# A change to a kernel

A Trainium2 kernel in raw Bass. Each change is traced through the code before it is run; then its result is given, and at the end why.

## The inputs

From the reference program:

~~~python
D_MODEL = 2048
BATCH = 1
SEQ = 512
DEPTH = 1
DEC_BATCH = 8
DEC_SEQ = 1
PAST_LEN = 4096
PAGE_SIZE = 128
ATT_HD = 64
ATT_HEADS_PER_GROUP = 8
DIL_PAIRS = ((128, 1), (512, 4), (2048, 16))
N_DIL = len(DIL_PAIRS)
ATT_WIDTH = N_DIL * ATT_HEADS_PER_GROUP * ATT_HD
QBLK = 128
CHUNK = 128
GM_HEADS = 4
GM_HD = 128
GM_WIDTH = GM_HEADS * GM_HD
MIX_WIDTH = ATT_WIDTH + GM_WIDTH
IN_WIDTH = 3 * ATT_WIDTH + 2 * GM_WIDTH
N_KEYS = 128
N_EXPERTS = N_KEYS * N_KEYS
PEER_HEADS = 8
PEER_DKEY = 256
PEER_TOPK = 16
PEER_TOK_BLOCK = 128
EPS = 1e-6
kernel_name = "hybrid_dilattn_gmlp_peer_decoder_step"
_drawn_inputs = setup_inputs
def setup_inputs(seed: int = 0) -> dict:
    key = jax.random.key(seed)
    ks = jax.random.split(key, 22)
    D = D_MODEL
    def nrm(k, shape, s):
        return jax.random.normal(k, shape, jnp.float32) * s
    nbuf = [min(w, PAST_LEN) for w, _ in DIL_PAIRS]
    return {
        "x_prompt": nrm(ks[0], (BATCH, SEQ, D), 1.0),
        "x_sample": nrm(ks[1], (DEC_BATCH, DEC_SEQ, D), 1.0),
        "c_prompt": nrm(ks[2], (BATCH, D), 1.0),
        "c_sample": nrm(ks[3], (DEC_BATCH, D), 1.0),
        "cache_kv_dil1": nrm(ks[4], (DEPTH, DEC_BATCH, nbuf[0], 2, ATT_HEADS_PER_GROUP, ATT_HD), 1.0),
        "cache_kv_dil4": nrm(ks[5], (DEPTH, DEC_BATCH, nbuf[1], 2, ATT_HEADS_PER_GROUP, ATT_HD), 1.0),
        "cache_kv_dil16": nrm(ks[6], (DEPTH, DEC_BATCH, nbuf[2], 2, ATT_HEADS_PER_GROUP, ATT_HD), 1.0),
        "w_ada": nrm(ks[7], (DEPTH, D, 6 * D), 0.5 * D ** -0.5),
        "b_ada": nrm(ks[8], (DEPTH, 6 * D), 0.02),
        "norm_g": 1.0 + nrm(ks[9], (DEPTH, 4, D), 0.05),
        "w_in": nrm(ks[10], (DEPTH, D, IN_WIDTH), D ** -0.5),
        "gm_ln_g": 1.0 + nrm(ks[11], (DEPTH, GM_HEADS, GM_HD), 0.05),
        "gm_ln_b": nrm(ks[12], (DEPTH, GM_HEADS, GM_HD), 0.02),
        "w_s": nrm(ks[13], (DEPTH, GM_HEADS, CHUNK, CHUNK), CHUNK ** -0.5),
        "b_s": 1.0 + nrm(ks[14], (DEPTH, GM_HEADS, CHUNK), 0.1),
        "w_out": nrm(ks[15], (DEPTH, MIX_WIDTH, D), MIX_WIDTH ** -0.5),
        "w_q": nrm(ks[16], (DEPTH, D, PEER_HEADS * PEER_DKEY), D ** -0.5),
        "sub_keys": nrm(ks[17], (DEPTH, 2, N_KEYS, PEER_DKEY // 2), (PEER_DKEY // 2) ** -0.5),
        "expert_u": nrm(ks[18], (DEPTH, N_EXPERTS, D), D ** -0.5),
        "expert_v": nrm(ks[19], (DEPTH, N_EXPERTS, D), 1.0),
    }
def setup_inputs(seed=0):
    import zlib
    import numpy as np
    out = dict(_drawn_inputs(seed))
    spreads = {}
    factors = {'gm_ln_b': 2.871}
    for name, (base, spread) in spreads.items():
        noise = np.random.default_rng([zlib.crc32(name.encode()), seed]).standard_normal(out[name].shape)
        drawn = base * np.exp(spread * noise) if base else spread * noise
        out[name] = __import__('jax').numpy.asarray(drawn.astype(out[name].dtype))
    for name, factor in factors.items():
        out[name] = (out[name] * factor).astype(out[name].dtype)
    return out
~~~

## The kernel

This version passes the check below. Parts that the changes do not touch are left out, as marked.

~~~python
from contextlib import ExitStack
import numpy as np
import concourse.bass as bass
from concourse import mybir
ALU = mybir.AluOpType
ACT = mybir.ActivationFunctionType
F32 = mybir.dt.float32
U32 = mybir.dt.uint32
AX_X = mybir.AxisListType.X
ds = bass.ds
P = 128
D = 2048
KD = D // P
# ... lines 14 to 16 left out
TOK = SEQ + NS
# ... lines 18 to 24 left out
WIN = 3 * ATT + 2 * GM
# ... lines 26 to 29 left out
CK = 256
R = 4
# ... lines 32 to 56 left out
class Chain:
    def __init__(self, eng, sem, base=0):
        self.eng, self.sem, self.base, self.n = eng, sem, base, 0
    def link(self, ins):
        ins.then_inc(self.sem, 1)
        self.n += 1
        self.eng.wait_ge(self.sem, self.base + self.n)
def repeat(eng, count, body):
    body(0)
    if count > 1:
        with eng.Fori(1, count) as i:
            body(i)
# ... lines 69 to 75 left out
def identity(nc, pool, ident, made):
    nc.gpsimd.memset(ident[:], 0.0).then_inc(made, 1)
    pool.wait_ge(made, 1)
    nc.gpsimd.affine_select(out=ident[:], in_=ident[:], compare_op=ALU.not_equal, fill=1.0, base=0,
                            pattern=[[-1, P]], channel_multiplier=1).then_inc(made, 1)
def modulation_stage(nc, ident, ident_made, c_prompt, c_sample, w_ada, b_ada, norm_g, mods_d):
    N = 512
    CHUNKS = 6 * D // N
    w_view = w_ada[0].rearrange("(k p) n -> p k n", p=P)
    b_row = b_ada[0:1, :]
    with Stage(nc, "ada") as m:
        cond = m.sb("cond", [ROWS, D])
        act_c = m.sb("act_c", [ROWS, D])
# ... lines 89 to 91 left out
        gains = m.sb("gains", [ROWS, 4, D])
        mods = m.sb("mods", [ROWS, 6, D])
# ... lines 94 to 102 left out
        folded, stored = m.sem("folded"), m.sem("stored")
        block = m.block()
        @block.sync
        def _(sp):
# ... lines 107 to 114 left out
            repeat(sp, CHUNKS // 2, chunk_pair)
            sp.wait_ge(folded, 4)
            sp.dma_start(mods_d.rearrange("r s n -> r (s n)"), mods_flat).then_inc(stored, 16)
            sp.wait_ge(stored, 16)
# ... lines 119 to 128 left out
        def _(pe):
# ... lines 130 to 143 left out
            repeat(pe, CHUNKS // 2, chunk_pair)
        @block.vector
        def _(dve):
            dve.wait_ge(turned, 1)
            nc.vector.tensor_copy(condT[:], psT[:]).then_inc(condT_ready, 1)
            def chunk_pair(i):
                for j in range(2):
                    dve.wait_ge(chunk_done[j], i + 1)
                    dve.wait_ge(bias_in[j], 16 * i + 16)
                    nc.vector.tensor_tensor(mods_flat[:, ds((2 * i + j) * N, N)], acc[j][0:ROWS, :], bias[:, j],
                                            ALU.add).then_inc(biased[j], 1)
            repeat(dve, CHUNKS // 2, chunk_pair)
            dve.wait_ge(g_in, 16)
            for j in range(2):
                dve.wait_ge(biased[j], CHUNKS // 2)
            for scale, g in ((SC1, 0), (SC2, 2)):
                nc.vector.scalar_tensor_tensor(mods[:, scale], mods[:, scale], 1.0, gains[:, g], ALU.add,
# ... lines 161 to 169 left out
def turn(nc, pe, src, n, psT, ident, psT_free, turned, done):
    for q in range(4):
        if done + q >= 3:
            pe.wait_ge(psT_free, done + q - 2)
        for b in range(4):
            k = 4 * q + b
            last = nc.tensor.transpose(psT[:, (done + q) % 3, b, 0:n], src[0:n, k * P:(k + 1) * P], ident[0:n, 0:n])
        last.then_inc(turned, 1)
def width(tiles):
    return sum(n for _, n, _ in tiles)
def rows_of(tiles, prompt, sample):
    return [prompt[at:at + n, :] if at < SEQ else sample for at, n, _ in tiles]
class TurnedProduct:
    def __init__(self, m, nc, ident, tiles, hT, w):
        self.nc, self.ident, self.tiles, self.hT, self.w, self.W = nc, ident, tiles, hT, w, width(tiles)
# ... lines 185 to 200 left out
    def turn_back(self, pe, c, b):
        pe.wait_ge(self.copied[b], c + 1)
        after(pe, self.used[b], c)
        for t, (_, n, col) in enumerate(self.tiles):
# ... lines 205 to 211 left out
    def place(self, dve, c, place_of):
        for b in range(2):
            dve.wait_ge(self.turned[b], c + 1)
            for t, (_, n, _) in enumerate(self.tiles):
# ... lines 216 to 220 left out
def projection_stage(nc, name, tiles, ident, x_prompt, x_sample, mods_d, w_in, proj_d, slots=None, scores_d=None):
    CHUNKS = WIN // CK
    NTL = len(tiles)
    w_view = w_in[0].rearrange("(k p) n -> p k n", p=P)
    x_rows = rows_of(tiles, x_prompt[0], x_sample.rearrange("b s d -> (b s) d"))
    proj_rows = rows_of(tiles, proj_d, proj_d[SEQ:TOK, :])
    with Stage(nc, name) as m:
        x = m.sb("x", [P, 2, D])
        sq = m.sb("sq", [P, D])
        kinds = [P, NS] if tiles[-1][1] == NS else [P]
        scale = [m.sb(f"scale{n}", [n, D]) for n in kinds]
        shift = [m.sb(f"shift{n}", [n, D]) for n in kinds]
        stat = m.sb("stat", [P, 3, NTL])
        eps = m.sb("eps", [P, 1])
        hT = m.sb("hT", [P, KD, width(tiles)])
        w = m.sb("w", [P, 2, KD, CK])
        out = m.sb("out", [P, 2, NTL, CK])
        psT = m.ps("psT", [P, 3, 4, P])
        product = TurnedProduct(m, nc, ident, tiles, hT, w) if len(kinds) == 2 else None
        acc = [] if product else [m.ps(f"acc{t}", [P, 512]) for t in range(NTL)]
        mod_in, eps_set, squared, rooted, inverse, scaled, shifted, turned, psT_free = (m.sem(s) for s in (
            "mod_in", "eps_set", "squared", "rooted", "inverse", "scaled", "shifted", "turned", "psT_free"))
        x_in, w_ready, acc_full, out_full, stored = (m.pair(s) for s in ("x_in", "w_ready", "acc_full", "out_full", "stored"))
# ... lines 244 to 249 left out
        def _(sp):
            for t, (at, n, _) in enumerate(tiles):
                if t >= 2:
                    sp.wait_ge(turned, 4 * (t - 1))
                sp.dma_start(x[0:n, t % 2], x_rows[t]).then_inc(x_in[t % 2], 16)
# ... lines 255 to 257 left out
            def load(j, c):
                sp.dma_start(w[:, j], w_view[:, :, ds(c * CK, CK)]).then_inc(w_ready[j], 16)
            def store(j, i):
                if product:
                    product.wait_for(sp, product.used, 2 * i + j + 1)
                else:
                    sp.wait_ge(out_full[j], NTL * i + NTL)
                for t, (at, n, _) in enumerate(tiles):
                    sp.dma_start(proj_rows[t][:, ds((2 * i + j) * CK, CK)], out[0:n, j, t]).then_inc(stored[j], 16)
            load(0, 0)
            load(1, 1)
            if slots:
                sp.dma_start(scores[:].rearrange("p s k -> p (s k)"), scores_d[0:P, :]).then_inc(scores_in, 16)
                sp.dma_start(slots.h2[:], slots.h2_d[0:P, :]).then_inc(slots.h2_in, 16)
            with sp.Fori(0, CHUNKS // 2 - 1) as i:
                for j in range(2):
                    if product:
                        product.wait_for(sp, product.full, 2 * i + j + 1)
                    else:
                        sp.wait_ge(acc_full[j], NTL * i + NTL)
                    load(j, 2 * i + j + 2)
                    store(j, i)
            for j in range(2):
                store(j, CHUNKS // 2 - 1)
            for j in range(2):
                sp.wait_ge(stored[j], 16 * NTL * CHUNKS // 2)
        @block.gpsimd
        def _(pool):
# ... lines 286 to 289 left out
            with pool.Fori(0, PH) as i:
                pool.wait_ge(picker.done, i + 1)
                slots.gather_round(pool, 0, i)
            with pool.Fori(PH, CHUNKS // 2 + 1) as i:
                slots.gather_round(pool, 0, i)
        @block.scalar
        def _(act):
            act.wait_ge(eps_set, 1)
            for t, (at, n, c) in enumerate(tiles):
                act.wait_ge(x_in[t % 2], 16 * (t // 2 + 1))
# ... lines 300 to 304 left out
                nc.scalar.activation(stat[0:n, 1, t:t + 1], stat[0:n, 0, t:t + 1], ACT.Sqrt, bias=eps[0:n, :],
                                     scale=1.0 / D).then_inc(rooted, 1)
# ... lines 307 to 310 left out
            def chunk_pair(i):
                for j in range(2):
# ... lines 313 to 315 left out
                    if slots:
                        for k in range(R // 2):
                            slots.weigh(act, i, R // 2 * j + k)
                    after(act, stored[j], 16 * NTL * i)
                    for t, (at, n, _) in enumerate(tiles):
                        act.wait_ge(acc_full[j], NTL * i + t + 1)
                        nc.scalar.copy(out[0:n, j, t], acc[t][0:n, 0:CK]).then_inc(out_full[j], 1)
            def picking_pair(i):
                picker.exponentials(act, i + 1)
                act.wait_ge(picker.done, i + 1)
                chunk_pair(i)
            if slots:
                picker.exponentials(act, 0)
                repeat(act, PH - 1, picking_pair)
                act.wait_ge(picker.done, PH)
                with act.Fori(PH - 1, CHUNKS // 2) as i:
                    chunk_pair(i)
            else:
                repeat(act, CHUNKS // 2, chunk_pair)
        @block.vector
        def _(dve):
            for t, (at, n, _) in enumerate(tiles):
# ... lines 338 to 347 left out
                nc.vector.tensor_tensor(xt, xt, shift[s][0:n, :], ALU.add).then_inc(shifted, 1)
            def chunk_pair(i):
                for j in range(2):
                    after(dve, stored[j], 16 * NTL * i)
                    product.place(dve, 2 * i + j, lambda t, b: out[0:tiles[t][1], j, t, b * P:(b + 1) * P])
            if product:
                repeat(dve, CHUNKS // 2, chunk_pair)
# ... lines 355 to 368 left out
            with dve.Fori(0, PH - 1) as i:
                pick(i + 1)
                slots.sum_round(dve, i)
            with dve.Fori(PH - 1, CHUNKS // 2) as i:
                slots.sum_round(dve, i)
        @block.tensor
        def _(pe):
            for t, (at, n, _) in enumerate(tiles):
                pe.wait_ge(shifted, t + 1)
                turn(nc, pe, x[:, t % 2], n, psT, ident, psT_free, turned, 4 * t)
            pe.wait_ge(psT_free, 4 * NTL)
            def chunk_pair(i):
                for j in range(2):
# ... lines 382 to 385 left out
                    after(pe, out_full[1 - j], NTL * (i + j))
                    for t, (at, n, c) in enumerate(tiles):
                        for k in range(KD):
                            last = nc.tensor.matmul(acc[t][0:n, 0:CK], hT[:, k, c:c + n], w[:, j, k, :],
                                                    start=(k == 0), stop=(k == KD - 1))
                        last.then_inc(acc_full[j], 1)
            repeat(pe, CHUNKS // 2, chunk_pair)
            if product:
                product.turn_back(pe, CHUNKS - 1, 1)
class Slots:
    def __init__(self, ctx, nc, ident, expert_u, expert_v, experts, gates, h2_d):
        self.nc, self.ident, self.experts, self.gates, self.h2_d = nc, ident, experts, gates, h2_d
# ... lines 398 to 400 left out
        self.u, self.v = buffer("u", [P, R, D]), buffer("v", [P, R, D])
        self.h2, self.sum = buffer("h2", [P, D]), buffer("sum", [P, D])
# ... lines 403 to 409 left out
        at = bass.IndirectOffsetOnAxis(ap=ids, axis=0)
        pool.indirect_dma_start(self.u[:, j], None, self.U, at).then_inc(self.u_in[j], 16)
        pool.indirect_dma_start(self.v[:, j], None, self.V, at).then_inc(self.v_in[j], 16)
    def gather_round(self, pool, t, i):
        n = ROUNDS * t + i
        for j in range(R):
            pool.wait_ge(self.dotted[j], n + 1)
            pool.wait_ge(self.v_used[j], n + 1)
            self.nc.gpsimd.tensor_copy(self.row_ids[:, j], self.experts[:, t, ds(R * i + j, 1)])\
                .then_inc(self.ids_set, 1)
            pool.wait_ge(self.ids_set, R * n + j + 1)
            pool.sem_inc(self.carrier, 1)
            self.gather(pool, j, self.row_ids[:, j])
    def dot(self, dve, n, j, h2):
        dve.wait_ge(self.u_in[j], 16 * n + 16)
        u = self.u[:, j]
        self.nc.vector.tensor_tensor_reduce(u, u, h2, 1.0, 0.0, ALU.mult, ALU.add, self.dots[:, j:j + 1])\
            .then_inc(self.dotted[j], 1)
# ... lines 428 to 432 left out
    def weigh(self, act, n, j):
        self.activate(act, n, j)
        self.nc.scalar.activation(self.weight[:, j:j + 1], self.gelu[:, j:j + 1], ACT.Copy,
                                  scale=self.gates[:, 0, ds(R * n + j, 1)]).then_inc(self.weighted[j], 1)
    def add(self, dve, n, j):
        dve.wait_ge(self.weighted[j], n + 1)
        dve.wait_ge(self.v_in[j], 16 * n + 16)
        dve.wait_ge(self.v_used[j - 1], n + 2 if j else n + 1)
        self.nc.vector.scalar_tensor_tensor(self.sum[:], self.v[:, j], self.weight[:, j:j + 1], self.sum[:],
                                            ALU.mult, ALU.add).then_inc(self.v_used[j], 1)
    def sum_round(self, dve, n):
        self.dot(dve, n, 0, self.h2[:])
        for j in range(R):
            if j + 1 < R:
                self.dot(dve, n, j + 1, self.h2[:])
            self.add(dve, n, j)
def mixer_stage(nc, name, tiles, F, ident, proj_d, cache, gm_ln_g, gm_ln_b, w_s, b_s, mix_d, outs, slots=None, base=0):
# ... lines 450 to 463 left out
    NTL = len(tiles)
    PROMPTS = NTL - samples
    round_of = lambda r, h: HEADS // R * r + (base + h // R)
    lag = lambda h: (2, 2, 5)[h] if h < 3 else 3
    with Stage(nc, name) as m:
# ... lines 469 to 518 left out
        def _(sp):
# ... lines 520 to 532 left out
            for t, (at, n, _) in enumerate(tiles[2:], 2):
# ... lines 534 to 540 left out
            repeat(sp, F, load_qk)
            def load_sample(i):
                for j in range(2):
                    b = 2 * i + j
                    row = proj_d[ds(b + SEQ, 1), :]
                    cached = [cache[g][0, ds(b, 1)].rearrange("a (j s) c h d -> (a j) s c (h d)", s=dil)[:, 0]
                              for g, (win, dil) in enumerate(WINDOWS)]
# ... lines 548 to 558 left out
            if samples:
                repeat(sp, NS // 2, load_sample)
            n = 0
            for g, (win, dil) in enumerate(WINDOWS):
# ... lines 563 to 573 left out
            sp.wait_ge(S["g_stored"], 16 * NTL)
# ... lines 575 to 577 left out
        def _(pool):
            pool.wait_ge(S["g_const"], 16 * (4 + 2 * GM_HEADS))
            nc.gpsimd.affine_select(out=wn[:], in_=wn[:], compare_op=ALU.is_ge, fill=0.0, base=0,
# ... lines 581 to 586 left out
            chain.link(nc.gpsimd.affine_select(out=near[:], in_=near[:], compare_op=ALU.is_ge, fill=NEG, base=0,
                                               pattern=[[1, F], [-1, F], [-F, P]], channel_multiplier=F))
            chain.link(nc.gpsimd.affine_select(out=near[:], in_=near[:], compare_op=ALU.is_ge, fill=NEG, base=REACH,
                                               pattern=[[-1, F], [1, F], [F, P]], channel_multiplier=-F))
            chain.link(nc.gpsimd.affine_select(out=far[:], in_=far[:], compare_op=ALU.is_ge, fill=NEG, base=0,
                                               pattern=[[0, F], [0, 2], [-1, P]], channel_multiplier=1))
            chain.link(nc.gpsimd.iota(steps[:, 2], pattern=[[-1, P]], base=P, channel_multiplier=1))
            def store_att(r):
                if slots:
                    for k in range(HEADS // R):
                        slots.gather_round(pool, 0, HEADS // R * r + (base + 1 + k))
# ... lines 598 to 600 left out
            repeat(pool, F, store_att)
# ... lines 602 to 607 left out
        def _(dve):
# ... lines 609 to 618 left out
            for t, (at, n, _) in enumerate(tiles):
# ... lines 620 to 626 left out
                g.link(nc.vector.tensor_reduce(mean, wh, AX_X, ALU.add))
# ... lines 628 to 630 left out
                nc.vector.tensor_reduce(var, sqh, AX_X, ALU.add).then_inc(S["g_var"], 1)
# ... lines 632 to 635 left out
                nc.vector.tensor_tensor(w, w, shift[0:n], ALU.add).then_inc(S["g_normed"], 1)
# ... lines 637 to 639 left out
                if n == P:
                    dve.wait_ge(S["z_done"], t + 1)
                    for h in range(GM_HEADS):
                        last = nc.vector.scalar_tensor_tensor(go[:, h], psO[:, 0, h * P:(h + 1) * P], bT[:, h:h + 1],
                                                              u[:, h], ALU.add, ALU.mult)
                else:
                    dve.wait_ge(S["g_normed"], t + 1)
                    g.link(nc.vector.tensor_tensor(go, wh, w00[:].to_broadcast(bc), ALU.mult))
                    g.link(nc.vector.tensor_tensor(go, go, b00[:].to_broadcast(bc), ALU.add))
# ... lines 649 to 659 left out
            def fold_tile(r):
                for h in range(HEADS):
# ... lines 662 to 664 left out
                    nc.vector.scalar_tensor_tensor(scores[:, h % 3, 0:NEAR], psS[:, h % 2, 0:NEAR], SCALE,
                                                   near[:, ds(r, 1)].rearrange("p a b k -> p (a b k)"), ALU.mult, ALU.add)
                    nc.vector.scalar_tensor_tensor(scores[:, h % 3, NEAR:KEYS], psS[:, 2 + h % 2, 0:KEYS - NEAR], SCALE,
                                                   far[:, ds(r, 1)].rearrange("p a b k -> p (a b k)"),
                                                   ALU.mult, ALU.add).then_inc(S["masked"], 1)
# ... lines 670 to 672 left out
                    if slots:
                        slots.dot(dve, round_of(r, h), h % R, slots.h2[:])
                        if h:
                            slots.add(dve, round_of(r, h - 1), (h - 1) % R)
                    if h >= 2:
                        finish(r, h - 2)
                if slots:
                    slots.add(dve, round_of(r, HEADS - 1), R - 1)
                finish(r, HEADS - 2)
                finish(r, HEADS - 1)
            repeat(dve, F, fold_tile)
            def sample_pair(i):
                c = Chain(dve, S["schain"], 2 * LINKS * i)
                grouped = lambda a: a.rearrange("p (g w) -> p g w", g=GROUPS)
                for j in range(2):
# ... lines 688 to 690 left out
                    nc.vector.tensor_reduce(s24[:, j], prod[:, j].rearrange("p (g h d) -> p g h d", g=GROUPS, h=HEADS),
                                            AX_X, ALU.add).then_inc(S["s_scored"], 1)
                    c.link(nc.vector.tensor_tensor(oprod[:, j], own[:, j, 0], own[:, j, 1], ALU.mult))
                    c.link(nc.vector.tensor_reduce(oself[:, j, :, 0], oprod[:, j], AX_X, ALU.add))
# ... lines 695 to 732 left out
            if samples:
                repeat(dve, NS // 2, sample_pair)
        @block.scalar
        def _(act):
            for t, (at, n, _) in enumerate(tiles):
# ... lines 738 to 762 left out
            def fold_tile(r):
# ... lines 764 to 773 left out
                for h in range(HEADS):
# ... lines 775 to 777 left out
                    if slots:
                        slots.weigh(act, round_of(r, h), h % R)
# ... lines 780 to 783 left out
            repeat(act, F, fold_tile)
# ... lines 785 to 797 left out
            if samples:
                repeat(act, NS // 2, sample_pair)
        @block.tensor
        def _(pe):
# ... lines 802 to 875 left out
            repeat(pe, F, fold_tile)
# ... lines 877 to 905 left out
            repeat(pe, NS // 2, sample_pair)
def output_stage(nc, name, tiles, ident, x_prompt, x_sample, mods_d, w_out, mix_d, hT, x1_d, h2_d, slots=None, base=0):
    CHUNKS = D // CK
    NTL = len(tiles)
    HALF = KD // 2
    w_view = w_out[0].rearrange("(k p) n -> p k n", p=P)
    x_rows = rows_of(tiles, x_prompt[0], x_sample.rearrange("b s d -> (b s) d"))
    with Stage(nc, name) as m:
        xin = m.sb("xin", [P, 2, D])
        y = m.sb("y", [P, NTL, D])
        w = m.sb("w", [P, 2, KD, CK])
# ... lines 917 to 919 left out
        if tiles[-1][1] == NS:
            for s in vec:
                vec[s].append(m.sb(f"vec_s{s}", [NS, D])[:])
        stat = m.sb("stat", [P, 6, NTL])
        eps = m.sb("eps", [P, 1])
        psT = m.ps("psT", [P, 3, 4, P])
        product = TurnedProduct(m, nc, ident, tiles, hT, w) if tiles[-1][1] == NS else None
        acc = [] if product else [m.ps(f"acc{t}", [P, 512]) for t in range(NTL)]
        mix_in, x_in, w_ready, acc_full, copied = (m.pair(s) for s in ("mix_in", "x_in", "w_ready", "acc_full", "copied"))
        mod_in, eps_set, turned, psT_free, squared, rooted, chain_v, x1_done, h2_done, stored = (m.sem(s) for s in (
            "mod_in", "eps_set", "turned", "psT_free", "squared", "rooted", "chain", "x1_done", "h2_done", "stored"))
        block = m.block()
        @block.sync
        def _(sp):
            for t, (at, n, _) in enumerate(tiles):
                if t >= 2:
                    sp.wait_ge(turned, 4 * (t - 1))
                sp.dma_start(xin[0:n, t % 2], mix_d[at:at + n, :]).then_inc(mix_in[t % 2], 16)
            def chunk_pair(i):
                for j in range(2):
                    if not product:
                        after(sp, acc_full[j], NTL * i)
                    elif not isinstance(i, int):
                        product.wait_for(sp, product.full, 2 * i + j - 1)
                    sp.dma_start(w[:, j], w_view[:, :, ds((2 * i + j) * CK, CK)]).then_inc(w_ready[j], 16)
            repeat(sp, CHUNKS // 2, chunk_pair)
            for t in range(2):
                n = tiles[t][1]
                if t == 0:
                    sp.wait_ge(turned, 4 * NTL)
                sp.dma_start(xin[0:n, t], x_rows[t]).then_inc(x_in[t], 16)
            if product:
                product.wait_for(sp, product.full, CHUNKS)
            for j in range(0 if product else 2):
# ... lines 954 to 974 stand in the diff
                for q in range(4):
                    act.wait_ge(turned, 4 * t + q + 1)
                    nc.scalar.copy(hT[:, 4 * q:4 * q + 4, c:c + n], psT[:, (4 * t + q) % 3, :, 0:n])\
                        .then_inc(psT_free, 1)
            def chunk_pair(i):
                for j in range(2):
                    if product:
                        product.copy(act, 2 * i + j)
                        continue
                    for t, (at, n, _) in enumerate(tiles):
                        if slots and t < R // 2:
                            slots.weigh(act, base + i, R // 2 * j + t)
                        act.wait_ge(acc_full[j], NTL * i + t + 1)
                        nc.scalar.copy(y[0:n, t, ds((2 * i + j) * CK, CK)], acc[t][0:n, 0:CK]).then_inc(copied[j], 1)
            repeat(act, CHUNKS // 2, chunk_pair)
            act.wait_ge(eps_set, 1)
            if product:
                product.wait_for(act, product.used, CHUNKS)
                product.wait_for(act, product.full, CHUNKS)
            for j in range(0 if product else 2):
                act.wait_ge(copied[j], NTL * CHUNKS // 2)
                act.wait_ge(acc_full[j], NTL * CHUNKS // 2)
            for t, (at, n, c) in enumerate(tiles):
                for part, src in ((0, y[0:n, t]), (1, xin[0:n, t % 2])):
                    if part:
                        act.wait_ge(x1_done, t + 1)
                    if t or part:
                        act.wait_ge(squared, 2 * t + part)
                    s = 3 * part
                    nc.scalar.activation(sq[0:n, :], src, ACT.Square, accum_out=stat[0:n, s, t:t + 1]).then_inc(squared, 1)
                    act.wait_ge(squared, 2 * t + part + 1)
                    nc.scalar.activation(stat[0:n, s + 1, t:t + 1], stat[0:n, s, t:t + 1], ACT.Sqrt, bias=eps[0:n, :],
                                         scale=1.0 / D).then_inc(rooted, 1)
                for q in range(4):
# ... lines 1009 to 1014 stand in the diff
                for j in range(2):
                    product.place(dve, 2 * i + j,
                                  lambda t, b: y[0:tiles[t][1], t, ds((2 * i + j) * CK + b * P, P)])
            if product:
                repeat(dve, CHUNKS // 2, chunk_pair)
            if slots:
                repeat(dve, CHUNKS // 2, lambda i: slots.sum_round(dve, base + i))
            chain = Chain(dve, chain_v)
            dve.wait_ge(mod_in, 16 * sum(len(v) for v in vec.values()))
            for t, (at, n, _) in enumerate(tiles):
                gate, scale, shift = (vec[s][-1 if n == NS else 0][0:n] for s in (GT1, SC2, SH2))
                yt, xt = y[0:n, t], xin[0:n, t % 2]
                dve.wait_ge(rooted, 2 * t + 1)
                chain.link(nc.vector.reciprocal(stat[0:n, 2, t:t + 1], stat[0:n, 1, t:t + 1]))
                chain.link(nc.vector.scalar_tensor_tensor(yt, yt, stat[0:n, 2, t:t + 1], gate, ALU.mult, ALU.mult))
                dve.wait_ge(x_in[t % 2], 16 * (t // 2 + 1))
                nc.vector.tensor_tensor(xt, xt, yt, ALU.add).then_inc(x1_done, 1)
                dve.wait_ge(rooted, 2 * t + 2)
# ... lines 1033 to 1038 stand in the diff
                pe.wait_ge(mix_in[t % 2], 16 * (t // 2 + 1))
                turn(nc, pe, xin[:, t % 2], n, psT, ident, psT_free, turned, 4 * t)
            pe.wait_ge(psT_free, 4 * NTL)
            def chunk_pair(i):
                for j in range(2):
                    pe.wait_ge(w_ready[j], 16 * i + 16)
                    if product:
                        product.multiply(pe, 2 * i + j, j)
                        continue
                    for t, (at, n, c) in enumerate(tiles):
                        after(pe, copied[1 - j], 0 if isinstance(i, int) and not j else NTL * (i + j - 1) + t + 1)
                        for k in range(KD):
                            last = nc.tensor.matmul(acc[t][0:n, 0:CK], hT[:, k, c:c + n], w[:, j, k, :],
                                                    start=(k == 0), stop=(k == KD - 1))
                        last.then_inc(acc_full[j], 1)
            repeat(pe, CHUNKS // 2, chunk_pair)
            if product:
                product.turn_back(pe, CHUNKS - 1, 1)
            for t, (at, n, _) in enumerate(tiles):
                pe.wait_ge(h2_done, t + 1)
                turn(nc, pe, y[:, t], n, psT, ident, psT_free, turned, 4 * (NTL + t))
class Picker:
    LINKS, MIN = 18, -3.0e38
    def __init__(self, m, nc, scores, experts, gates):
        self.nc, self.scores, self.experts, self.gates = nc, scores, experts, gates
        self.keys, self.left = m.sb("keys", [P, 2, NKEYS]), m.sb("left", [P, 2, NKEYS])
        self.best, self.place = m.sb("best", [P, 2, TOPK]), m.sb("place", [P, 2, TOPK], U32)
        self.placef = m.sb("placef", [P, 2, TOPK])
        self.sums, self.sums_left = m.sb("sums", [P, 1, TOPK * TOPK]), m.sb("sums_left", [P, 1, TOPK * TOPK])
        self.picked, self.pos = m.sb("picked", [P, 1, TOPK]), m.sb("pos", [P, 1, TOPK], U32)
        self.half, self.halff = m.sb("half", [P, 2, TOPK], U32), m.sb("halff", [P, 2, TOPK])
        self.onehot, self.found = m.sb("onehot", [P, 2 * TOPK, TOPK]), m.sb("found", [P, 2, TOPK])
        self.row, self.rows = m.sb("row", [P, TOPK]), m.sb("rows", [P, SLOTS])
        self.expo, self.total = m.sb("expo", [P, TOPK]), m.sb("total", [P, 2])
        self.iota_i, self.iota_f = m.sb("iota_i", [P, TOPK], mybir.dt.int32), m.sb("iota_f", [P, TOPK])
        self.iota_set, self.chain, self.shifted, self.exped, self.done, self.carrier = (m.sem(s) for s in (
            "iota_set", "pick_chain", "pick_shifted", "pick_exped", "pick_done", "pick_carrier"))
    def number(self, pool):
        self.nc.gpsimd.iota(self.iota_i[:], pattern=[[1, TOPK]], base=0, channel_multiplier=0).then_inc(self.iota_set, 1)
# ... lines 1078 to 1095 left out
    def pick(self, dve, h, t, n):
# ... lines 1097 to 1101 left out
        c.link(v.tensor_tensor(self.sums[:, 0].rearrange("p (a b) -> p a b", a=TOPK),
                               self.best[:, 0].unsqueeze(2).to_broadcast(shape),
                               self.best[:, 1].unsqueeze(1).to_broadcast(shape), ALU.add))
# ... lines 1105 to 1117 left out
        c.link(v.tensor_reduce(self.found[:].rearrange("p a k -> p (a k)"), self.onehot[:], AX_X, ALU.add))
        c.link(v.scalar_tensor_tensor(self.row[:], self.found[:, 0], float(NKEYS), self.found[:, 1], ALU.mult, ALU.add))
# ... lines 1120 to 1125 left out
    def gate(self, dve, h, t, n):
# ... lines 1127 to 1129 left out
        self.nc.vector.tensor_scalar(of_tile(self.gates, t, ds(TOPK * h, TOPK)), self.expo[:], self.total[:, 1:2], None,
                                     ALU.mult).then_inc(self.done, 1)
        dve.wait_ge(self.done, n + 1)
def routing_stage(nc, name, tiles, ident, w_q, sub_keys, hT, scores_d, slots=None, base=0):
    CHUNKS = D // CK
    NTL, W = len(tiles), width(tiles)
    SEG = 2 * PH
    w_view = w_q[0].rearrange("(k p) n -> p k n", p=P)
    with Stage(nc, name) as m:
        w = m.sb("w", [P, 2, KD, CK])
        qrT = m.sb("qrT", [P, SEG, W])
        keys_n, keysT = m.sb("keys_n", [P, 2, P]), m.sb("keysT", [P, 2, P])
        sc = m.sb("sc", [P, 2, SEG, NKEYS])
        acc = [m.ps(f"acc{j}", [P, 512]) for j in range(2)]
        psC = m.ps("psC", [P, SEG, NKEYS])
        keys_in, keys_turned, keys_set, scored, sc_copied = (m.sem(s) for s in (
            "keys_in", "keys_turned", "keys_set", "scored", "sc_copied"))
        w_ready, acc_full, copied, stored = (m.pair(s) for s in ("w_ready", "acc_full", "copied", "stored"))
        block = m.block()
        @block.sync
        def _(sp):
            sp.dma_start(keys_n[:], sub_keys[0].rearrange("a k c -> k a c")).then_inc(keys_in, 16)
            def chunk_pair(i):
                for j in range(2):
                    if not isinstance(i, int):
                        sp.wait_ge(acc_full[0], 2 * i + j - 1)
                        sp.wait_ge(acc_full[1], 2 * i + j - 1)
                    sp.dma_start(w[:, j], w_view[:, :, ds((2 * i + j) * CK, CK)]).then_inc(w_ready[j], 16)
            repeat(sp, CHUNKS // 2, chunk_pair)
            for t, (at, n, _) in enumerate(tiles):
                sp.wait_ge(sc_copied, t + 1)
                sp.dma_start(scores_d[at:at + n, :], sc[0:n, t % 2].rearrange("p s k -> p (s k)")).then_inc(stored[t % 2], 16)
            for j in range(2):
                sp.wait_ge(stored[j], 16 * ((NTL + 1 - j) // 2))
# ... lines 1164 to 1170 stand in the diff
            nc.scalar.copy(keysT[:], psC[:, 0:2]).then_inc(keys_set, 1)
            def chunk_pair(i):
                for j in range(2):
                    for b in range(2):
                        if slots:
                            slots.weigh(act, base + i, R // 2 * j + b)
                        act.wait_ge(acc_full[b], 2 * i + j + 1)
                        nc.scalar.copy(flat(qrT[:, ds(2 * (2 * i + j) + b, 1)]), acc[b][:, 0:W]).then_inc(copied[b], 1)
            repeat(act, CHUNKS // 2, chunk_pair)
            for t, (at, n, _) in enumerate(tiles):
                act.wait_ge(scored, t + 1)
# ... lines 1182 to 1191 stand in the diff
            for a in range(2):
                last = nc.tensor.transpose(psC[:, a], keys_n[:, a], ident[:])
            last.then_inc(keys_turned, 1)
            def chunk_pair(i):
                for j in range(2):
                    pe.wait_ge(w_ready[j], 16 * i + 16)
                    for b in range(2):
                        after(pe, copied[b], 2 * i + j)
                        for k in range(KD):
                            last = nc.tensor.matmul(acc[b][:, 0:W], w[:, j, k, b * P:(b + 1) * P], hT[:, k, :],
                                                    start=(k == 0), stop=(k == KD - 1))
                        last.then_inc(acc_full[b], 1)
            repeat(pe, CHUNKS // 2, chunk_pair)
            pe.wait_ge(keys_set, 1)
            for b in range(2):
                pe.wait_ge(copied[b], CHUNKS)
            for t, (at, n, c) in enumerate(tiles):
                if t:
                    pe.wait_ge(sc_copied, t)
                for s in range(SEG):
                    last = nc.tensor.matmul(psC[0:n, s], qrT[:, s, c:c + n], keysT[:, s % 2], start=True, stop=True)
                last.then_inc(scored, 1)
def expert_stage(nc, ident, mods_d, x1_d, h2_d, scores_d, slots, base, experts, gates, outs):
    N = 512
    SEG = 2 * PH
    LAST = NT * ROUNDS
    with Stage(nc, "exp") as m:
        x1, y = m.sb("x1", [P, D]), m.sb("y", [P, D])
        gain_p, gain_s = m.sb("gain_p", [P, D]), m.sb("gain_s", [NS, D])
        h2_odd, h2_s = m.sb("h2_odd", [P, D]), m.sb("h2_s", [P, 2, D])
        scores = m.sb("scores", [P, SEG, NKEYS])
        diag = m.sb("diag", [P, R, P])
# ... lines 1224 to 1228 left out
        acc = m.ps("acc", [P, D])
# ... lines 1230 to 1234 left out
        chain_v, tile_dotted, acc_full, squared, rooted, y_done, stored, s_turned, s_kept = (m.sem(s) for s in (
            "chain_v", "tile_dotted", "acc_full", "squared", "rooted", "y_done", "stored", "s_turned", "s_kept"))
        block = m.block()
        h2 = lambda t: h2_odd if t % 2 else slots.h2
# ... lines 1239 to 1241 left out
        def over_rounds(eng, t, own, middle, plain):
            at = base
# ... lines 1244 to 1254 left out
        def _(sp):
            load_mods(sp, mods_d, GT2, [gain_p, gain_s], gain_in)
            for t in range(NT):
                if t:
                    sp.wait_ge(tile_dotted, t)
                if t + 1 < NT:
                    sp.dma_start(h2(t + 1)[:], h2_d[rows(t + 1), :]).then_inc(slots.h2_in, 16)
                    if t:
                        sp.wait_ge(picker.done, n_pick(t + 1, 0))
                    sp.dma_start(scores_flat, scores_d[rows(t + 1), :]).then_inc(scores_in, 16)
                else:
                    sp.wait_ge(picker.done, n_pick(NT, 0))
                    sp.dma_start(scores_flat[0:NS], scores_d[SEQ:TOK, :]).then_inc(scores_in, 16)
                if t:
                    sp.wait_ge(y_done, t)
                    sp.dma_start(outs[0][0, rows(t - 1), :], y[:]).then_inc(stored, 16)
                sp.dma_start(x1[:], x1_d[rows(t), :]).then_inc(x1_in, 16)
            for b in range(NS):
                if b >= 2:
                    sp.wait_ge(slots.dotted[(b - 2) % R], LAST + (b - 2) // R + 2)
                sp.dma_start(h2_s[:, b % 2], bcast(h2_d[SEQ + b:SEQ + b + 1, :], P)).then_inc(h2_s_in[b % 2], 16)
                if b == 1:
                    sp.wait_ge(y_done, NT)
                    sp.dma_start(outs[0][0, rows(NT - 1), :], y[:]).then_inc(stored, 16)
                    sp.dma_start(x1[0:NS], x1_d[SEQ:TOK, :]).then_inc(x1_in, 16)
            sp.wait_ge(y_done, NT + 1)
            sp.dma_start(outs[1].rearrange("b s d -> (b s) d"), y[0:NS]).then_inc(stored, 16)
            sp.wait_ge(stored, 16 * (NT + 1))
        @block.gpsimd
        def _(pool):
# ... lines 1285 to 1288 left out
            for t in range(NT):
                if t == 0:
                    with pool.Fori(base + 1, ROUNDS) as i:
                        slots.gather_round(pool, 0, i)
                    continue
                with pool.Fori(0, PH) as i:
                    pool.wait_ge(picker.done, i + n_pick(t, 1))
                    slots.gather_round(pool, t, i)
                with pool.Fori(PH, ROUNDS) as i:
                    slots.gather_round(pool, t, i)
# ... lines 1299 to 1305 left out
        def _(dve):
            picker.prepare(dve)
            def finish_tile(n, gain, t):
# ... lines 1309 to 1313 left out
                nc.vector.tensor_tensor(y[0:n], y[0:n], x1[0:n], ALU.add).then_inc(y_done, 1)
# ... lines 1315 to 1317 left out
            def tile(t):
                dve.wait_ge(slots.h2_in, 16 * t + 16)
                def plain(i):
                    for j in range(R):
                        slots.dot(dve, i + ROUNDS * t, j, h2(t)[:])
# ... lines 1323 to 1346 left out
            for b in range(NS):
                dve.wait_ge(h2_s_in[b % 2], 16 * (b // 2 + 1))
                slots.dot(dve, LAST + b // R, b % R, h2_s[:, b % 2])
            finish_tile(NS, gain_s, NT)
        @block.scalar
        def _(act):
            def weigh(t, i, j):
                n = ROUNDS * t + i
                slots.activate(act, n, j)
                nc.scalar.activation(slots.weight[:, j:j + 1], slots.gelu[:, j:j + 1], ACT.Copy,
                                     scale=gates[:, t, ds(R * i + j, 1)]).then_inc(weight_set, 1)
                act.wait_ge(weight_set, R * (n - base) + j + 1)
                nc.scalar.activation(diag[:, j], ident[:], ACT.Copy, scale=slots.weight[:, j:j + 1])\
                    .then_inc(slots.weighted[j], 1)
            def norm(n, t):
                act.wait_ge(acc_full, t + 1)
                if t:
                    act.wait_ge(stored, 16 * t)
# ... lines 1365 to 1367 left out
                nc.scalar.activation(stat[0:n, 1:2], stat[0:n, 0:1], ACT.Sqrt, bias=eps[0:n], scale=1.0 / D)\
                    .then_inc(rooted, 1)
            def tile(t):
                def plain(i):
                    for j in range(R):
                        weigh(t, i, j)
                def own(h, i):
                    picker.exponentials(act, h + n_pick(t, 0))
                    act.wait_ge(picker.done, h + n_pick(t, 0))
                    plain(i)
                def middle(at):
                    if t + 1 < NT:
                        picker.exponentials(act, n_pick(t + 1, 0))
                        act.wait_ge(picker.done, n_pick(t + 1, 1))
                        return 0
                    with act.Fori(0, PH) as h:
                        picker.exponentials(act, h + n_pick(NT, 0))
                        act.wait_ge(picker.done, h + n_pick(NT, 0))
# ... lines 1386 to 1400 left out
        def _(pe):
            pe.wait_ge(const, 3)
            def spread(lhsT, rows, **flags):
                for c in range(D // N):
                    last = nc.tensor.matmul(acc[:, c * N:(c + 1) * N], lhsT, rows[:, c * N:(c + 1) * N], **flags)
                return last
            def add(n):
                for j in range(R):
                    pe.wait_ge(slots.weighted[j], n + 1)
                    pe.wait_ge(slots.v_in[j], 16 * n + 16)
                    spread(diag[:, j], slots.v[:, j], start=False, stop=False).then_inc(slots.v_used[j], 1)
            def tile(t):
                if t == 0:
                    spread(ident[:], slots.sum, start=True, stop=False)
                else:
                    pe.wait_ge(rooted, t)
                    for c in range(D // N):
                        nc.tensor.matmul(acc[:, c * N:(c + 1) * N], zero[:, 0:P], zero[:], start=True, stop=False)
                with pe.Fori(base if t == 0 else 0, ROUNDS) as i:
                    add(ROUNDS * t + i)
                for c in range(D // N):
# ... lines 1422 to 1425 left out
            pe.wait_ge(picker.done, PH * NT)
# ... lines 1427 to 1429 left out
            for b in range(NS):
# ... lines 1431 to 1433 left out
                for c in range(D // N):
                    last = nc.tensor.matmul(acc[0:NS, c * N:(c + 1) * N], col[:, b], slots.v[:, j, c * N:(c + 1) * N],
                                            start=(b == 0), stop=(b == NS - 1))
                last.then_inc(slots.v_used[j], 1)
            for j in range(R):
                pe.wait_ge(slots.v_used[j], LAST + NS // R + 1)
            pe.sem_inc(acc_full, 1)
def program(nc, x_prompt, x_sample, c_prompt, c_sample, cache1, cache4, cache16, w_ada, b_ada, norm_g, w_in,
            gm_ln_g, gm_ln_b, w_s, b_s, w_out, w_q, sub_keys, expert_u, expert_v, outs):
    scratch = lambda name, shape: nc.dram_tensor(name, shape, F32, kind="Internal").ap()
    mods_d = scratch("mods_d", (ROWS, 6, D))
    proj_d = scratch("proj_d", (TOK, WIN))
    mix_d = scratch("mix_d", (TOK, D))
    x1_d = scratch("x1_d", (TOK, D))
    h2_d = scratch("h2_d", (TOK, D))
    scores_d = scratch("scores_d", (TOK, 2 * PH * NKEYS))
    with ExitStack() as ctx:
        ident = ctx.enter_context(nc.sbuf_tensor("ident", [P, P], F32))
        ident_made = nc.alloc_semaphore("ident_made")
        modulation_stage(nc, ident, ident_made, c_prompt, c_sample, w_ada, b_ada, norm_g, mods_d)
        buffer = lambda name, shape, dt=F32: ctx.enter_context(nc.sbuf_tensor(name, shape, dt))
        cache = (cache1, cache4, cache16)
        experts, gates = buffer("experts", [P, NT + 1, SLOTS], U32), buffer("gates", [P, NT + 1, SLOTS])
        projection_stage(nc, "proj1", FIRST, ident, x_prompt, x_sample, mods_d, w_in, proj_d)
        mixer_stage(nc, "mix1", FIRST, 1, ident, proj_d, cache, gm_ln_g, gm_ln_b, w_s, b_s, mix_d, outs)
        with nc.sbuf_tensor("hT1", [P, KD, width(FIRST)], F32) as hT:
            output_stage(nc, "out1", FIRST, ident, x_prompt, x_sample, mods_d, w_out, mix_d, hT, x1_d, h2_d)
            routing_stage(nc, "route1", FIRST, ident, w_q, sub_keys, hT, scores_d)
        slots = Slots(ctx, nc, ident, expert_u, expert_v, experts, gates, h2_d)
        projection_stage(nc, "proj2", SECOND, ident, x_prompt, x_sample, mods_d, w_in, proj_d, slots, scores_d)
        done = WIN // CK // 2
        mixer_stage(nc, "mix2", SECOND, NT, ident, proj_d, cache, gm_ln_g, gm_ln_b, w_s, b_s, mix_d, outs, slots, done)
# ... lines 1466 to 1474 stand in the diff
_OUTS = [(1, SEQ, D), (NS, 1, D)] + [(1, 1, min(w, SEQ), 2, HEADS, HD) for w, _ in WINDOWS] \
    + [(1, NS, 1, 2, HEADS, HD)] * 3 + [(1, NS, 1, GM_HEADS, GM // GM_HEADS)]
def kernel(**inputs):
    import concourse.bacc as _bacc
    from concourse.bass_utils import run_bass_kernel_spmd as _run
    nc = _bacc.Bacc("TRN2", target_bir_lowering=False, num_devices=1)
    arrays, args = {}, []
    for name in _INS:
        a = np.ascontiguousarray(inputs[name])
        arrays[f"in_{name}_dram"] = a
        args.append(nc.dram_tensor(f"in_{name}_dram", a.shape, mybir.dt.from_np(a.dtype), kind="ExternalInput").ap())
    outs = [nc.dram_tensor(f"out_{i}_dram", shape, F32, kind="ExternalOutput").ap() for i, shape in enumerate(_OUTS)]
    program(nc, *args, outs)
    r = _run(nc, [arrays], core_ids=[0])
    return tuple(r.results[0][f"out_{i}_dram"] for i in range(len(_OUTS)))
~~~

## The check

Each version is built for the chip and then run in the instruction-level simulator with its race detector on. The run must end, and the outputs must be finite and agree with the reference within bounds. A version can fail by a data race, a semaphore race, a deadlock, NaN or inf, wrong values, a read of memory that it has not written, or a refusal by the build. The simulator fills memory that was never written with NaN and refuses most reads of bytes that still belong to an earlier tile.

## Change 1, to the kernel above

~~~diff
--- before.py
+++ after.py
@@ -954,21 +954,18 @@
                 sp.wait_ge(acc_full[j], NTL * CHUNKS // 2)
             for s in (GT1, SC2, SH2):
                 load_mods(sp, mods_d, s, vec[s], mod_in)
-            for t, (at, n, _) in enumerate(tiles[2:], 2):
-                sp.wait_ge(stored, 32 * (t - 1))
-                sp.dma_start(xin[0:n, t % 2], x_rows[t]).then_inc(x_in[t % 2], 16)
+            for t, (at, n, _) in enumerate(tiles):
+                sp.wait_ge(h2_done, t + 1)
+                sp.dma_start(x1_d[at:at + n, :], xin[0:n, t % 2]).then_inc(stored, 16)
+                sp.dma_start(h2_d[at:at + n, :], y[0:n, t]).then_inc(stored, 16)
+                sp.wait_ge(stored, 32 * (t + 1))
+                if t + 2 < NTL:
+                    sp.dma_start(xin[0:tiles[t + 2][1], t % 2], x_rows[t + 2]).then_inc(x_in[t % 2], 16)
         @block.gpsimd
         def _(pool):
             nc.gpsimd.memset(eps[:], EPS).then_inc(eps_set, 1)
             if slots:
-                repeat(pool, CHUNKS // 2, lambda i: slots.gather_round(pool, 0, base + 1 + i))
-            for t, (at, n, _) in enumerate(tiles):
-                pool.wait_ge(h2_done, t + 1)
-                if t:
-                    pool.wait_ge(stored, 32 * t)
-                pool.dma_start(x1_d[at:at + n, :], xin[0:n, t % 2]).then_inc(stored, 16)
-                pool.dma_start(h2_d[at:at + n, :], y[0:n, t]).then_inc(stored, 16)
-            pool.wait_ge(stored, 32 * NTL)
+                repeat(pool, CHUNKS // 2 + 1, lambda i: slots.gather_round(pool, 0, base + 1 + i))
         @block.scalar
         def _(act):
             for t, (at, n, c) in enumerate(tiles):
@@ -1009,6 +1006,10 @@
                     act.wait_ge(turned, 4 * (NTL + t) + q + 1)
                     nc.scalar.copy(hT[:, 4 * q:4 * q + 4, c:c + n], psT[:, (4 * (NTL + t) + q) % 3, :, 0:n])\
                         .then_inc(psT_free, 1)
+                if slots:
+                    slots.weigh(act, base + CHUNKS // 2, t)
+            if slots:
+                slots.weigh(act, base + CHUNKS // 2, R - 1)
         @block.vector
         def _(dve):
             def chunk_pair(i):
@@ -1033,6 +1034,14 @@
                 chain.link(nc.vector.reciprocal(stat[0:n, 5, t:t + 1], stat[0:n, 4, t:t + 1]))
                 chain.link(nc.vector.scalar_tensor_tensor(yt, xt, stat[0:n, 5, t:t + 1], scale, ALU.mult, ALU.mult))
                 nc.vector.tensor_tensor(yt, yt, shift, ALU.add).then_inc(h2_done, 1)
+                if slots:
+                    slots.dot(dve, base + CHUNKS // 2, t, slots.h2[:])
+                    if t:
+                        slots.add(dve, base + CHUNKS // 2, t - 1)
+            if slots:
+                slots.dot(dve, base + CHUNKS // 2, R - 1, slots.h2[:])
+                for j in range(R - 2, R):
+                    slots.add(dve, base + CHUNKS // 2, j)
         @block.tensor
         def _(pe):
             for t, (at, n, _) in enumerate(tiles):
@@ -1164,7 +1173,7 @@
         @block.gpsimd
         def _(pool):
             if slots:
-                repeat(pool, CHUNKS // 2, lambda i: slots.gather_round(pool, 0, base + 1 + i))
+                repeat(pool, CHUNKS // 2 + 1, lambda i: slots.gather_round(pool, 0, base + 1 + i))
         @block.scalar
         def _(act):
             act.wait_ge(keys_turned, 1)
@@ -1182,10 +1191,14 @@
                 if t >= 2:
                     act.wait_ge(stored[t % 2], 16 * (t // 2))
                 nc.scalar.copy(sc[0:n, t % 2], psC[0:n]).then_inc(sc_copied, 1)
+                if slots:
+                    slots.weigh(act, base + CHUNKS // 2, t)
+            if slots:
+                slots.weigh(act, base + CHUNKS // 2, R - 1)
         @block.vector
         def _(dve):
             if slots:
-                repeat(dve, CHUNKS // 2, lambda i: slots.sum_round(dve, base + i))
+                repeat(dve, CHUNKS // 2 + 1, lambda i: slots.sum_round(dve, base + i))
         @block.tensor
         def _(pe):
             pe.wait_ge(keys_in, 16)
@@ -1466,9 +1479,9 @@
         done += NT * HEADS // R
         with nc.sbuf_tensor("hT2", [P, KD, width(SECOND)], F32) as hT:
             output_stage(nc, "out2", SECOND, ident, x_prompt, x_sample, mods_d, w_out, mix_d, hT, x1_d, h2_d, slots, done)
-            done += D // CK // 2
+            done += D // CK // 2 + 1
             routing_stage(nc, "route2", SECOND, ident, w_q, sub_keys, hT, scores_d, slots, done)
-            done += D // CK // 2
+            done += D // CK // 2 + 1
         expert_stage(nc, ident, mods_d, x1_d, h2_d, scores_d, slots, done, experts, gates, outs)
 _INS = ['x_prompt', 'x_sample', 'c_prompt', 'c_sample', 'cache_kv_dil1', 'cache_kv_dil4', 'cache_kv_dil16', 'w_ada',
         'b_ada', 'norm_g', 'w_in', 'gm_ln_g', 'gm_ln_b', 'w_s', 'b_s', 'w_out', 'w_q', 'sub_keys', 'expert_u', 'expert_v']
~~~

### Trace

**Step 1. Hunks in order.**
- `output_stage` sync: the tail loop runs over all tiles. It waits on `h2_done`, stores `xin` to `x1_d` and `y` to `h2_d`, waits on `stored`, then reloads `xin` for tile t+2 (`x_in`).
- `output_stage` gpsimd: the stores are removed and the gathers go from 4 rounds to 5.
- `output_stage` scalar: `weigh(base + 4, t)` per tile, then `weigh(base + 4, R - 1)`.
- `output_stage` vector: `dot` and `add` of round `base + 4`, interleaved with the tiles.
- `routing_stage` gpsimd: 5 gather rounds.
- `routing_stage` scalar: `weigh` of round `base + 4`, spread over the tiles.
- `routing_stage` vector: 5 `sum_round` calls.
- `program`: `done` grows by 5 after each of the two stages.

**Step 2. How many tiles has SECOND?** The definition is left out. In the old scalar body `if product: ... continue` skips every `weigh`, so a stage with slots has no product and hence no NS tile. FIRST has the sample tile and prompt tile 0, because proj2 reads `scores_d[0:P]` and `h2_d[0:P]`, written by the FIRST stages. The other prompt tiles number NT - 1 = 3. With NTL = 3 the added scalar code weighs slots 0, 1, 2 and then 3, each once. The definition stays unseen, but three fits every printed use.

**Step 3. Round numbers.** WIN = 3·1536 + 2·512 = 5632, or 22 chunks of 256, so proj2 sums rounds 0..10 and gathers 0..11 (`Fori(PH, CHUNKS // 2 + 1)`). `done` = 11. mix2 has 4·8/4 = 8 rounds: it sums 11..18 and gathers 12..19. `done` = 19. The new out2 gathers `base+1+i`, 20..24, and sums 19..22 plus round 23. `done` = 24. route2 gathers 25..29 and sums 24..28. `done` = 29. The expert stage gathers `Fori(base + 1, ROUNDS)`, 30 and 31, and PE adds from 29. ROUNDS is 128/4 = 32. No round is skipped or repeated.

**Step 4. Gather waits.** `gather_round` for n waits `dotted[j]` and `v_used[j]` at n+1. `add` waits `v_used[j-1] >= n + 2` for j > 0, so both semaphores evidently start at 1 (the preset is in unseen lines). The added gather 24 needs 25, which is 1 + 24 completions, rounds 0..23. Round 23 is now dotted and added inside out2, so this is met there. In route2 gather 29 needs 30, rounds 0..28, which five `sum_round` calls supply. `ids_set` waits for `R * n + j + 1`: the rounds stay consecutive across stages, and n = 24 follows n = 23 exactly.

**Step 5. Vector order in out2's tail.** `sum_round` issues dot0, dot1, add0, dot2, add1, dot3, add2, add3. The added code gives t=0: dot0; t=1: dot1, add0; t=2: dot2, add1; then dot3 and `range(R - 2, R)`, add2, add3. The sequence is identical. add0 of round 23 waits `v_used[3] >= 24`, met by round 22. The chained sum is covered by `dve.wait_ge(self.v_used[j - 1], ...)`. The in-place write of `u` has its `u_in` wait in `dot`.

**Step 6. Is there a cycle between DVE, ACT, PE and SP?** First trip, t=0: DVE sends `h2_done` 1 before dot0. PE turns `y[0]`, ACT copies the four groups, then weighs slot 0, which needs dot0; DVE issued that with no wait on ACT's weigh. At t=1 DVE needs `rooted` 3, which ACT produces after weigh 0; dot0 is already issued, so this clears. DVE then sends `h2_done` 2, dots 1, and add0 waits `weighted[0]` at 24, already posted or coming. At t=2 DVE waits `x_in[0] >= 32`: SP issues that load after `h2_done` 1 and `stored` 32, neither of which needs tile 2. ACT's weigh 1 needs dot1, issued before add0. `rooted` 5 follows. After the loop dot3 is issued before add2; add2 needs weigh 2, which needs turns of tile 2, which need `h2_done` 3, already sent. The graph has no cycle. Gather 23 needs only round 22, so the dots have data.

**Step 7. Overwrites of `xin` and `y`.** The reload of `xin[0]` for tile 2 follows `sp.wait_ge(stored, 32 * (t + 1))` at 32, when both stores of tile 0 have landed. The full increments of all DMAs so far on `stored` are awaited. ACT's Square read of `xin` precedes `rooted` 2, awaited by DVE before `h2_done`. DVE's own read of `xt` into `yt` is chained and awaited before the last add. For t=1 and t=2, `t + 2 < NTL` is false, and `stored` reaches 96 at the end. FIRST has NTL = 2: no reload, final value 64, all awaited by SP, so the removed `pool.wait_ge(stored, 32 * NTL)` has its replacement.

**Step 8. Does the store see finished data?** `x1_d` reads `xin` written under `x1_done`. ACT waits `x1_done`, then posts `rooted` 2t+2, which DVE awaits before `h2_done`. The `h2_d` store reads `y` after the instruction that carries `h2_done`. PE also reads `y`, read against read. The stores are plain F32 copies with 128 or 8 rows, legal on the SP queue.

**Step 9. Could ACT overwrite `weight` or `gelu` too early?** The body of `activate` is largely left out. Its call order stays (n, 0..3) with n rising, also from out2's 23 to route2's 24. `weight[3]` of round 23 is written after dot3, issued after add0 waited `v_used[3] >= 24`, provided `activate` waits for the dot, as its data requires. Gate column `R * n + j` = 95 at n = 23, j = 3, inside 128. `slots.h2` is not rewritten until the expert stage.

**Step 10. route2 tail.** ACT weighs rounds 24..27 in the chunk pairs, then slots 0, 1, 2 of round 28 after each `sc_copied`, then slot 3. DVE's fifth `sum_round` needs only these and gather 28. PE waits on `sc_copied`, SP on `sc_copied`, ACT on `stored` of tile 0 at t=2; none of them waits on DVE except through ACT's dots. Closed by that independence.

**Step 11. Expert stage with base 29.** `weight_set` counts from `R * (n - base)`, which shifts with base. PE runs `Fori(29, 32)` and Pool `Fori(30, 32)`, both non-empty. `over_rounds` starts with `at = base`, but its ten following lines are left out; whether three remaining rounds suit them instead of five is not visible. This is an open place, and no printed line contradicts it.

**Step 12. Weighing.** The riskiest new access is the SP reload of `xin[0]` beside the stores, closed by `sp.wait_ge(stored, 32 * (t + 1))`. The riskiest wait is gather 24, closed by round 23's added dots and adds. No fault follows from the printed lines, and the forecast is a pass, with residual doubt on `over_rounds` and `activate`.

Verdict before the run: it passes the check (chance of passing: 87 in 100).

### Result

The version passed the check.

## Why change 1 passed

A near version deadlocked:

~~~text
DeadlockException: Deadlock detected!
simulate(): machine quiescent with 11 timeline(s) still parked — deadlock:
  Core 0: DVE waits for SP, SP waits for PL, PL waits for PE, PE waits for DVE.
  The program has branches, so an instruction said to be still to come may never run.
  Core 0: DVE is stuck at I-5778 (TensorTensor, kernel.py:1035): out2_x_in0 (Sem127) is 16 and must be >= 32. SP I-5291 (DMACopy, kernel.py:959) would add 16, but SP is stuck at it.
[cut]
~~~

From that version to this one:

~~~diff
--- before.py
+++ after.py
@@ -955,7 +955,11 @@
             for s in (GT1, SC2, SH2):
                 load_mods(sp, mods_d, s, vec[s], mod_in)
-            for t, (at, n, _) in enumerate(tiles[2:], 2):
-                sp.wait_ge(stored, 32 * (t - 1))
-                sp.dma_start(xin[0:n, t % 2], x_rows[t]).then_inc(x_in[t % 2], 16)
+            for t, (at, n, _) in enumerate(tiles):
+                sp.wait_ge(h2_done, t + 1)
+                sp.dma_start(x1_d[at:at + n, :], xin[0:n, t % 2]).then_inc(stored, 16)
+                sp.dma_start(h2_d[at:at + n, :], y[0:n, t]).then_inc(stored, 16)
+                sp.wait_ge(stored, 32 * (t + 1))
+                if t + 2 < NTL:
+                    sp.dma_start(xin[0:tiles[t + 2][1], t % 2], x_rows[t + 2]).then_inc(x_in[t % 2], 16)
         @block.gpsimd
         def _(pool):
@@ -963,11 +967,4 @@
             if slots:
                 repeat(pool, CHUNKS // 2 + 1, lambda i: slots.gather_round(pool, 0, base + 1 + i))
-            for t, (at, n, _) in enumerate(tiles):
-                pool.wait_ge(h2_done, t + 1)
-                if t:
-                    pool.wait_ge(stored, 32 * t)
-                pool.dma_start(x1_d[at:at + n, :], xin[0:n, t % 2]).then_inc(stored, 16)
-                pool.dma_start(h2_d[at:at + n, :], y[0:n, t]).then_inc(stored, 16)
-            pool.wait_ge(stored, 32 * NTL)
         @block.scalar
         def _(act):
~~~

The risky place is the tail of `output_stage` on SECOND, where Pool now gathers one round more. Gather 24 waits for `dotted[j]` and `v_used[j]` at 25, so it needs all of round 23. DVE issues that round between its tiles, and `add` of slot 1 comes only after tile 2's work.

Tile 2's `dve.wait_ge(x_in[t % 2], 16 * (t // 2 + 1))` needs 32, so the reload of `xin` must not depend on gather 24. It does not: SP issues the stores itself, behind `sp.wait_ge(h2_done, t + 1)`, and reloads after `sp.wait_ge(stored, 32 * (t + 1))`. For tile 0 this needs only `h2_done` 1 and SP's own two stores.

The near version kept the stores on Pool after five gather rounds. Its message shows `out2_x_in0` at 16 of 32, with SP stuck at its reload, whose `sp.wait_ge(stored, 32 * (t - 1))` needs 32 from Pool. Pool was likely parked at gather 24, slot 1, on `v_used[1]`, whose `add` DVE issues only after the instruction it is stuck at. The message names PE after Pool, likely because PE also increments `v_used` in `expert_stage`. In the old kernel Pool's last gather there was 23, which needs only round 22, finished by `sum_round` before the tail. The rule comes from the code's wait order.

The trace in hindsight. The forecast was right. Step 6 decided it: it followed DVE's wait for `x_in[0]` at 32 back to SP's reload and found that this needs only `h2_done` 1 and `stored` 32. Steps 4 and 5 supply the rest: gather 24 needs 25, and round 23 supplies it.

One count in step 11, recounted: the marker after `at = base` leaves out lines 1244 to 1254, which are eleven lines, ten of them in `over_rounds`. Nothing rests on that count. Recounted: rounds 19 to 23 summed and 20 to 24 gathered in out2, 24 to 28 and 25 to 29 in route2, base 29, `stored` ending at 96, gate column 95.

Steps 2 and 7 rest on the tile lists, step 4 on the semaphore presets, step 9 on the body of `activate` and step 11 on `over_rounds`; all are left out. The pass settles the doubts of steps 9 and 11 for the simulator, not for the chip. Step 12 does not say that moving the stores off Pool is what makes the fifth gather round safe.

To carry over. When a prefetch round is added to an in-order queue, check what that round waits for against every instruction queued behind it: if the consumer that frees its slots waits, directly or through another engine, for one of those instructions before it frees them, the engines deadlock.
